# A change to a kernel

A Trainium2 kernel in raw Bass. Each change is traced through the code before it is run; then its result is given, and at the end why.

## The inputs

From the reference program:

~~~python
D_MODEL = 1024
BATCH = 1
SEQ = 512
DEPTH = 2
DEC_BATCH = 8
DEC_SEQ = 16
PAST_LEN = 1024
CHUNK = 64
A_HEADS = 16
A_HEAD_DIM = 64
A_WIDTH = A_HEADS * A_HEAD_DIM
A_DECAY_RANK = 64
A_ICLR_RANK = 64
A_GATE_RANK = 128
A_COLS = 3 * A_WIDTH + A_DECAY_RANK + A_ICLR_RANK + A_GATE_RANK
A_GN_EPS = 64e-5
B_HEADS = 4
B_KEY_DIM = 256
B_VAL_DIM = 512
B_QK_WIDTH = B_HEADS * B_KEY_DIM
B_V_WIDTH = B_HEADS * B_VAL_DIM
B_COLS = 2 * B_QK_WIDTH + 2 * B_V_WIDTH
GATE_COLS = 2 * D_MODEL
IN_COLS = A_COLS + B_COLS + GATE_COLS
FFN_HIDDEN = 4 * D_MODEL
ROPE_BASE = 10000.0
NORM_EPS = 1e-6
kernel_name = 'hybrid_rwkv7_retention_streaming_encoder_step'
_drawn_inputs = setup_inputs
def setup_inputs(seed: int = 0) -> dict:
    key = jax.random.key(seed)
    ks = jax.random.split(key, 32)
    f32 = jnp.float32
    def nrm(i, shape, scale):
        return jax.random.normal(ks[i], shape, f32) * scale
    return {
        'x_prompt': nrm(0, (BATCH, SEQ, D_MODEL), 1.0),
        'x_sample': nrm(1, (DEC_BATCH, DEC_SEQ, D_MODEL), 1.0),
        'state_shift': nrm(2, (DEPTH, DEC_BATCH, A_COLS), 1.0),
        'state_rwkv': nrm(3, (DEPTH, DEC_BATCH, A_HEADS, A_HEAD_DIM, A_HEAD_DIM), 0.3),
        'state_ret': nrm(4, (DEPTH, DEC_BATCH, B_HEADS, B_KEY_DIM, B_VAL_DIM), 0.3),
        'c_prompt': nrm(5, (BATCH, D_MODEL), 1.0),
        'c_sample': nrm(6, (DEC_BATCH, D_MODEL), 1.0),
        'ada_w': nrm(7, (DEPTH, D_MODEL, 6 * D_MODEL), 0.5 * D_MODEL ** -0.5),
        'ada_b': nrm(8, (DEPTH, 6 * D_MODEL), 0.02),
        'norm_pre': 1.0 + nrm(9, (DEPTH, 2, D_MODEL), 0.02),
        'norm_post': 1.0 + nrm(10, (DEPTH, 2, D_MODEL), 0.02),
        'w_in': nrm(11, (DEPTH, D_MODEL, IN_COLS), D_MODEL ** -0.5),
        'a_mu': jax.random.uniform(ks[12], (DEPTH, A_COLS), f32, 0.0, 1.0),
        'a_w0': jax.random.uniform(ks[13], (DEPTH, A_WIDTH), f32, -6.0, -1.0),
        'a_w2': nrm(14, (DEPTH, A_DECAY_RANK, A_WIDTH), 0.1),
        'a_a0': nrm(15, (DEPTH, A_WIDTH), 0.1),
        'a_a2': nrm(16, (DEPTH, A_ICLR_RANK, A_WIDTH), 0.5 * A_ICLR_RANK ** -0.5),
        'a_g2': nrm(17, (DEPTH, A_GATE_RANK, A_WIDTH), A_GATE_RANK ** -0.5),
        'a_kk': 0.85 + nrm(18, (DEPTH, A_WIDTH), 0.05),
        'a_ka': 1.0 + nrm(19, (DEPTH, A_WIDTH), 0.05),
        'a_rk': nrm(20, (DEPTH, A_HEADS, A_HEAD_DIM), 0.1),
        'a_ln_w': 1.0 + nrm(21, (DEPTH, A_WIDTH), 0.02),
        'a_ln_b': nrm(22, (DEPTH, A_WIDTH), 0.02),
        'w_branch_a': nrm(23, (DEPTH, A_WIDTH, D_MODEL), A_WIDTH ** -0.5),
        'w_branch_b': nrm(24, (DEPTH, B_V_WIDTH, D_MODEL), B_V_WIDTH ** -0.5),
        'w_out': nrm(25, (DEPTH, D_MODEL, D_MODEL), D_MODEL ** -0.5),
        'w_ffn_up': nrm(26, (DEPTH, D_MODEL, FFN_HIDDEN), D_MODEL ** -0.5),
        'w_ffn_down': nrm(27, (DEPTH, FFN_HIDDEN, D_MODEL), FFN_HIDDEN ** -0.5),
    }
def setup_inputs(seed=0):
    import zlib
    import numpy as np
    out = dict(_drawn_inputs(seed))
    spreads = {}
    factors = {'norm_post': 4.794, 'a_ln_w': 8.0, 'a_ln_b': 8.0}
    for name, (base, spread) in spreads.items():
        noise = np.random.default_rng([zlib.crc32(name.encode()), seed]).standard_normal(out[name].shape)
        drawn = base * np.exp(spread * noise) if base else spread * noise
        out[name] = __import__('jax').numpy.asarray(drawn.astype(out[name].dtype))
    for name, factor in factors.items():
        out[name] = (out[name] * factor).astype(out[name].dtype)
    return out
~~~

## The kernel

This version passes the check below. Parts that the changes do not touch are left out, as marked.

~~~python
import numpy as np
import concourse.bass as bass
from concourse import mybir
from contextlib import ExitStack
F32 = mybir.dt.float32
F32R = mybir.dt.float32r
ACT = mybir.ActivationFunctionType
ALU = mybir.AluOpType
D = 1024
DEPTH = 2
SEQ, DEC_B, DEC_T, PAST = 512, 8, 16, 1024
TOK = SEQ + DEC_B * DEC_T
HALF = TOK // 2
NBLK = TOK // 128
PB = SEQ // 128
KD = D // 128
A_COLS, B_COLS = 3328, 6144
A_T = A_COLS // 128
# ... lines 19 to 25 left out
NSTREAM = 1 + DEC_B
SCR = 20508
C_ID, C_BD, C_ONE = 0, 128, 256
C_SU, C_SUS, C_IU, C_IUS = 384, 512, 640, 768
C_LC = 896
C_HM = C_LC + 64 * LEVELS
C_EP = C_HM + 2
# ... lines 33 to 39 stand in the diff
K_QD = K_MS + RH * 128
K_KP = K_QD + RH * DEC_T
K_KS = K_KP + RH * PB
NC2 = K_KS + RH * 2
def shape_constants():
# ... lines 45 to 58 left out
        at = C_LC if lv == 0 else C_LC + 64 + 64 * lv
# ... lines 60 to 66 left out
    reset = np.ones(TOK, np.float32)
    reset[0:SEQ:128] = 0
    reset[SEQ::DEC_T] = 0
# ... lines 70 to 75 stand in the diff
    ang = (inv.astype(np.float32)[:, None] * pos[None, :]).astype(np.float32).astype(np.float64)
    k[:, K_COS:K_COS + TOK], k[:, K_SIN:K_SIN + TOK] = np.cos(ang), np.sin(ang)
# ... lines 78 to 93 left out
FILLS = ["fa"] + [f"f{p}" for p in range(PAIRS)] + ["fz"]
OWN_TILES = dict(zip(FILLS, [2] + [7] * (PAIRS - 1) + [10, 3]))
POINTS = {"in": 2, "v": 1, "s": 1, "y": 1, "x": 1, "t": 1, "z": 1, "lt": 0, "la": 2, "lb": 2, "uw": 2, "ca": 1, "cb": 1, "pre": 1, "post": 2, "end": 99}
def filler(l, name):
    g = number_jobs()[0][l, name]
    first = sum(OWN_TILES[n] for n in FILLS[:FILLS.index(name)])
# ... lines 100 to 103 left out
def jobs_of_layer():
    jobs = [("lora", 2, 8, "a"), ("rkv0", 3, 8, "a")]
    jobs += [(n, OWN_TILES[n] + 3 * (n[1].isdigit() and int(n[1]) < PAIRS - 1), 8, "a") for n in FILLS]
    jobs.append(("ba", 8, 8, "v"))
    for h in range(RH):
        jobs.append((f"bb{h}", 8, 4, "v"))
    jobs.append(("out", 8, 8, "v"))
    for f in range(8):
        jobs.append((f"up{f}", 4, 8, "a"))
        jobs.append((f"down{f}", 8, 4, "v"))
    return jobs
# ... lines 115 to 129 left out
STAGES = {
# ... lines 131 to 149 left out
    "ac_rt": [f"a{i}" for i in range(8)] + ["sd0", "sd1", "e0", "sd2", "e1", "sd3", "e2", "e3", "hi0", "hi1", "hi2", "sq4", "sd4", "sp0", "e4",
# ... lines 151 to 156 stand in the diff
    out = []
    for j in range(5):
        out += [f"hx{tag}.{j}"] * (j < 4) + [f"h{tag}.{j - 1}"] * (j > 0)
    return out
def count_marks(head, tail):
    out = []
    for l in range(DEPTH):
        out += [(l, n) for n in head(l)]
        out += [(l, n) for n in tail(l)]
# ... lines 166 to 179 stand in the diff
    PEV, VEV, ACV = marks_pe(), marks_ve(), marks_ac()
    def freed(g, by):
        return FREED_BY[:g].count(by)
    with ExitStack() as ctx:
        def sb(name, cols, dt=F32):
            return ctx.enter_context(nc.sbuf_tensor(name, [128, cols], dt))
        def sem(name):
            return ctx.enter_context(nc.semaphore(name))
# ... lines 188 to 190 left out
        c1 = sb("c1", NC1)
        par = sb("par", 162)
        mod = sb("mod", 48 * NSTREAM)
        mulp = sb("mulp", 4 * 8 * NSTREAM)
        nsh = sb("nsh", A_T * NSTREAM)
# ... lines 196 to 201 stand in the diff
            return buf[:].rearrange("p (t n) -> p t n", n=n)
# ... lines 203 to 206 left out
        ident, bones, ones = c1[:, C_ID:C_ID + 128], c1[:, C_BD:C_BD + 128], c1[:, C_ONE:C_ONE + 128]
        MOD = mod[:].rearrange("p (t s) -> p t s", s=NSTREAM)
        MUL = mulp[:].rearrange("p (w t s) -> p w t s", w=4, s=NSTREAM)
        NSH = nsh[:].rearrange("p (t s) -> p t s", s=NSTREAM)
        PSH = psh[:].rearrange("p (t s) -> p t s", s=DEC_B)
        P_ADA, P_PRE, P_POST, P_MU = 0, 48, 64, 80
        P_W0, P_A0, P_KK, P_KA, P_RK, P_LW, P_LB = (106 + 8 * i for i in range(7))
        def cut(at, cols, n=None):
            v = scr[:, at:at + cols]
# ... lines 216 to 222 stand in the diff
        RS, at3 = cut(at3, TOK)
# ... lines 224 to 230 stand in the diff
        RR, at = cut(at, 2 * TOK, TOK)
        KR2 = [cut(2 * TOK, 2 * d, d)[0] for d in (2 * TOK, 3 * TOK)]
        lam, at = cut(at, TOK)
        cu, at = cut(at, TOK)
        t1, at = cut(at, TOK)
        BO, at = cut(at, 2 * TOK, TOK)
        yb, at = cut(at, TOK)
        sc, at = cut(at, 2 * NBLK * 512)
# ... lines 239 to 245 left out
        XTF, at = cut(at, 2 * NBLK * 128, 128)
        TOKB, at = cut(at, NBLK * 512, 128)
        Z_, at = cut(at, 2 * NBLK * 64, 64)
        WT, at = cut(at, PB * 128, 128)
        U, at = cut(at, NBLK * 128, 128)
        T1 = U.rearrange("p t (q n) -> p (t q) n", n=64)
        SS, at = cut(at, 64)
        SSF, at = cut(at, 64)
        SPO, at = cut(at, 128)
        SU, at = cut(at, 128)
        PCS, at = cut(at, 2 * DEC_B, DEC_B)
        FP, at = cut(at, 2 * PB, PB)
        EM, at = cut(at, 2 * PB, PB)
        MID, at = cut(at, PB)
        KR, at = cut(at, 2 * NBLK, 2)
        GR, at = cut(at, 2 * NBLK, 2)
        assert at <= SCR - 2 * TOK, at
        ZT, _ = cut(SCR - 2 * TOK, 2 * TOK, TOK)
        RAW = acc[:, 0:3 * TOK].rearrange("p (t n) -> p t n", n=TOK)
        SN = acc[:, 3 * TOK:3 * TOK + 512].rearrange("p (b n) -> p b n", n=128)
        QK, at = cut(0, 4 * TOK, TOK)
        VY, at = cut(at, 4 * TOK, TOK)
        SG, at = cut(at, 4 * TOK, TOK)
        VT, at = cut(at, NBLK * RV, RV)
        KP, at = cut(at, PB * RK, RK)
        PT, at = cut(at, 1280 + 128)
        YT, at = cut(at, 3 * RV, RV)
        SR, at = cut(at, 3 * 1024, 1024)
        C2, at = cut(at, 2 * TOK + 652 + DEC_T)
# ... lines 275 to 279 left out
        RQ = lw[:, 1920:1920 + NBLK + 1]
# ... lines 281 to 287 stand in the diff
        pe_mark, ve_mark, ac_mark = sem("pe_mark"), sem("ve_mark"), sem("ac_mark")
        stage_sem = {n: sem(n) for n in STAGES}
        gate_first = [sem("gate_first0"), sem("gate_first1")]
        ya_hi, ya_lo, gate_in = sem("ya_hi"), sem("ya_lo"), [sem("gate_in0"), sem("gate_in1")]
        ve_order, ac_order = sem("ve_order"), sem("ac_order")
        w_in = [sem("w_in0"), sem("w_in1")]
        hi_done, lo_done, mm_done = sem("hi_done"), sem("lo_done"), sem("mm_done")
        psum_read_a, psum_read_v = sem("psum_read_a"), sem("psum_read_v")
        tmp_used, relu_done, sq_done, up_sq = sem("tmp_used"), sem("relu_done"), sem("sq_done"), sem("up_sq")
        const_in, par_in, ada_in, x_in, ret_in, rw_in, lw_in, m_in, x_back = (
            sem("const_in"), sem("par_in"), [sem("ada_in0"), sem("ada_in1")], sem("x_in"), sem("ret_in"), sem("rw_in"),
            sem("lw_in"), sem("m_in"), sem("x_back"))
# ... lines 300 to 305 stand in the diff
            sem("x_out"), sem("m_out"), sem("rw_out"), sem("sh_out"), sem("y_out"), sem("kp_out"))
        zero_done = sem("zero_done")
# ... lines 308 to 319 left out
        up_v = io["w_ffn_up"].rearrange("l (k p) (c n) -> l c p k n", p=128, n=128)
        down_v = io["w_ffn_down"].rearrange("l (f k p) (c n) -> l f c p k n", p=128, k=4, n=128)
# ... lines 322 to 328 stand in the diff
            if name == "rkv0":
# ... lines 330 to 334 left out
            if name in FILLS:
                _, kind, i = filler(l, name)[i]
# ... lines 337 to 349 left out
        def job_tiles(eng, l, name, tile, peel=0):
            g0 = START[l, name]
            n = dict((j[0], j[1]) for j in jobs_of_layer())[name]
            if n < 8 or name in FILLS or name == "ba":
                for i in range(n):
                    tile(g0 + i, i, (g0 + i) % 2)
                return
            for i in range(peel):
                tile(g0 + i, i, (g0 + i) % 2)
            with eng.Fori(peel // 2, n // 2) as turn:
                for s in range(2):
                    tile(turn * 2 + (g0 + s), turn * 2 + s, (g0 + s) % 2)
# ... lines 362 to 364 left out
        def part_of(l, name, emit, each=1):
            tiles_, units = units_in(name)
            at_ = [0]
            def point(where):
                count = POINTS[where if where in POINTS else where.rstrip("0123456789")] * each
# ... lines 370 to 378 left out
        def wait_mark(eng, which, *key):
            s_, v_ = {"pe": (pe_mark, PEV), "ve": (ve_mark, VEV), "ac": (ac_mark, ACV)}[which]
            eng.wait_ge(s_, v_[key])
# ... lines 382 to 384 left out
        def _(sp):
            def load_tile(l, name):
                kt = dict((j[0], j[2]) for j in jobs_of_layer())[name]
                def tile(g, i, s):
                    if isinstance(g, int) and g - 4 in spilled:
                        f, place = spilled[g - 4]
                        sp.wait_ge(psum_read_a, freed(g - 3, "a"))
                        sp.dma_start(scratch["z"][place], ZT[:, f % 2]).then_inc(z_out[f % 2], 16)
                    if not isinstance(g, int) or g >= 2:
                        sp.wait_ge(lo_done, g - 1)
                    if name == "ba" and i >= 2:
                        sp.wait_ge(psum_read_v, freed(g - 1, "v"))
                        sp.dma_start(ZT[:, i % 2], scratch["z"][GATE0 + i]).then_inc(gate_in[i % 2], 16)
                    sp.dma_start(WR[:, s, 0:kt], weight_of(l, name, i)).then_inc(w_in[s], 16)
                job_tiles(sp, l, name, tile, 4 if name[0] == "b" else 2)
# ... lines 400 to 405 left out
            sp.dma_start(c1[:], io["const1"]).then_inc(const_in, 16)
# ... lines 407 to 433 stand in the diff
                    src = io[nm][l]
                    src = src.rearrange("a b -> (a b)") if len(src.shape) == 2 else src
                    n = src.shape[0] // 128
                    po.dma_start(PR[r0:r0 + n, col:col + 128], src.rearrange("(t n) -> t n", n=128)).then_inc(par_in, 16)
                po.dma_start(lw[0:64, 0:D], io["a_w2"][l]).then_inc(lw_in, 16)
                po.dma_start(lw[64:128, 0:D], io["a_a2"][l]).then_inc(lw_in, 16)
                po.dma_start(lw[:, D:2 * D], io["a_g2"][l]).then_inc(lw_in, 16)
                if l:
                    wait_mark(po, "ve", l - 1, "x2")
                    wait_mark(po, "pe", l - 1, "ffn")
                po.dma_start(SHR[0:DEC_B, :], io["state_shift"][l]).then_inc(shr_in, 16)
                if l == 0:
                    wait_mark(po, "ac", 0, "x4")
# ... lines 447 to 520 left out
                for t in range(KD):
                    po.wait_ge(psum_read_v, freed(START[l, f"bb{RH - 1}"] + t, "v"))
                    po.dma_start(MS[:, t], scratch["m"][:, t]).then_inc(m_in, 16)
# ... lines 524 to 538 stand in the diff
            def mark(ins, *key):
                mark_n[0] += 1
                assert PEV[key] == mark_n[0], (key, mark_n)
                ins.then_inc(pe_mark, 1)
            def mm(out, lhsT, rhs, start=True, stop=True):
                return pe.matmul(out, lhsT, rhs, start=start, stop=stop, skip_group_check=True)
            def tr(out, in_):
                n = in_.shape[0]
                return pe.transpose(out, in_, c1[0:n, C_ID:C_ID + n])
# ... lines 548 to 550 left out
                    pe.wait_ge(psum_read_v, freed(g, "v"))
# ... lines 552 to 558 stand in the diff
                def operand(k, part):
# ... lines 560 to 581 left out
                def tile(g, i, s):
                    if parts and isinstance(i, int) and i < 2:
                        return
                    pe.wait_ge(lo_done, g + 1)
                    if not isinstance(i, int) or i >= 2:
                        pe.wait_ge(psum_read_a if by == "a" else psum_read_v, i + (freed(g0, by) - 1))
                    elif behind:
                        psum_clear(g - 1)
                    for k in range(kt):
                        if name[:2] == "do" and isinstance(i, int) and i == 0:
# ... lines 592 to 598 stand in the diff
                        last = mm(ps[:, bank + hf, 0:HALF], mat, src[:, i, HALF * hf:HALF * hf + HALF], i == 0, i == n - 1)
# ... lines 600 to 614 left out
            def units_of(l, name, each=1):
                g0, units = START[l, name], units_in(name)[1]
# ... lines 617 to 975 left out
            def norm_sums(l, name, wait, src):
                for j in range(4):
                    wait_mark(pe, "ac", l, f"{wait}.{j}")
                    for i in (2 * j, 2 * j + 1):
                        for hf in range(2):
                            last = mm(ps[:, hf, 0:HALF], ones, src[:, i, HALF * hf:HALF * hf + HALF], i == 0, i == KD - 1)
# ... lines 982 to 998 stand in the diff
                    for b in range(NBLK):
                        if b == 4:
                            wait_mark(pe, "ac", l, "x0")
                        for k in range(KD):
                            last = tr(ps[:, 2 * (b % 4) + k // 4, 128 * (k % 4):128 * (k % 4) + 128], XR[:, b, 128 * k:128 * k + 128])
# ... lines 1004 to 1032 stand in the diff
                pe.wait_ge(lw_in, 48 * (l + 1))
                point = units_of(l, "fa")
# ... lines 1035 to 1042 left out
                point("end")
                wait_stage(pe, "ac_ch", PAIRS * l + PAIRS - 1, "sout")
# ... lines 1045 to 1062 stand in the diff
            for b in range(NBLK):
                if b == 4:
                    wait_mark(pe, "ac", DEPTH - 1, "o0")
# ... lines 1066 to 1069 left out
        def _(ac):
            mark_n, order_n = [0], [0]
            def do(out, in_, f=ACT.Copy, **kw):
                order_n[0] += 1
                ac.activation(out, in_, f, **kw).then_inc(ac_order, 1)
                ac.wait_ge(ac_order, order_n[0])
            def mark(*key):
                mark_n[0] += 1
                assert ACV[key] == mark_n[0], (key, mark_n)
                ac.sem_inc(ac_mark, 1)
            def split(g, s, kt):
                ac.wait_ge(w_in[s], (g - s) * 8 + 16)
# ... lines 1082 to 1088 stand in the diff
                    par_ = i % 2 if isinstance(i, int) else (s - g0) % 2
                    if FREED_BY[g0] == "a":
# ... lines 1091 to 1096 left out
                        else:
                            if i + t0 >= 2:
                                ac.wait_ge(tmp_used, i + t0 - 1)
# ... lines 1100 to 1112 stand in the diff
                        split(g + 2, s, KT[g + 2])
# ... lines 1114 to 1116 left out
            def job_tiles_ve(eng, l, name, tile):
                g0 = START[l, name]
# ... lines 1119 to 1156 left out
            def evictions_of(l, name):
                tiles_ = filler(l, name)
                def beside(i, q):
                    if q == 3:
                        g, kind, o = tiles_[i]
                        if kind == "rkv":
                            ac.wait_ge(mm_done, g + 1)
                            ac.activation(halves(RAW[:, o]), two_banks(0), ACT.Copy).then_inc(psum_read_a, 1)
                        else:
                            f = l * SPILLED + o
                            if f >= 2:
                                ac.wait_ge(z_out[f % 2], 16 * (f // 2))
                            ac.wait_ge(mm_done, g + 1)
                            fn = ACT.Sigmoid if o >= Z_ALL else ACT.Silu if o % 12 >= 8 else ACT.Copy
                            ac.activation(halves(ZT[:, f % 2]), two_banks(0), fn).then_inc(psum_read_a, 1)
                        split_next(g, g % 2)
# ... lines 1173 to 1175 left out
                def beside(i, q):
                    if q == units - 1:
                        split_next(g0 + i, (g0 + i) % 2)
# ... lines 1179 to 1317 left out
            def retention(l, h):
# ... lines 1319 to 1416 left out
                point("end")
# ... lines 1418 to 1450 stand in the diff
                gemm(l, "lora")
                wait_mark(ac, "ve", l, "lora")
# ... lines 1453 to 1468 left out
                for t in range(4, 8):
                    wait_stage(ac, "ve_gn", PAIRS * l + t, "ya")
                    do(H[0][:, t], ACC[:, t])
                    ac.sem_inc(ya_hi, 1)
                for h in range(RH):
                    retention(l, h)
                gemm(l, f"bb{RH - 1}")
                for j in range(4):
# ... lines 1477 to 1498 stand in the diff
                mark(DEPTH - 1, f"o{b}")
        @block.vector
        def _(ve):
# ... lines 1502 to 1508 left out
            stt = lambda o, a, s, b, o0, o1: after(ve.scalar_tensor_tensor(o, a, s, b, o0, o1))
            MUL_, ADD, SUB = ALU.mult, ALU.add, ALU.subtract
            def mark(*key):
                mark_n[0] += 1
                assert VEV[key] == mark_n[0], (key, mark_n)
                ve.sem_inc(ve_mark, 1)
# ... lines 1515 to 1524 left out
            def gemm(l, name, beside=None):
                g0 = START[l, name]
# ... lines 1527 to 1546 left out
                def both(g, i, s):
                    tile(g, i, s)
                    split_next(g, s)
                    if beside:
                        beside(i)
# ... lines 1552 to 1563 left out
            def variance(l, tag, pe_name):
                wait_mark(ve, "pe", l, pe_name)
# ... lines 1566 to 1569 left out
            def by_stream(a):
# ... lines 1571 to 1578 stand in the diff
                        tt(S1[:, two], X[:, two], RS[:, None, :].to_broadcast([128, 2, TOK]), MUL_)
                        tt(by_stream(S1[:, two]), by_stream(S1[:, two]), of_stream(MUL[:, 2 * w, two]), MUL_)
                        tt(by_stream(S1[:, two]), by_stream(S1[:, two]), of_stream(MOD[:, 24 * w + 2 * j:24 * w + 2 * j + 2]), ADD)
                        mark(l, f"hx{tag}.{j}")
                    if j:
                        wait_mark(ve, "ac", l, f"hi{tag}.{j - 1}")
                        two = slice(2 * j - 2, 2 * j)
                        tt(H[1][:, two], S1[:, two], H[0][:, two].bitcast(F32), SUB)
                        mark(l, f"h{tag}.{j - 1}")
# ... lines 1588 to 1611 left out
            def low_parts_of(l, name):
                tiles_ = filler(l, name)
                def beside(i, q):
                    if q == 1 and to_split:
                        g = to_split.pop()
                        split_next(g, g % 2)
                    if q == 3:
                        to_split.append(tiles_[i][0])
# ... lines 1620 to 1847 left out
            def retention(l, h):
# ... lines 1849 to 1941 left out
                point("end")
            split(0, 0, 8)
# ... lines 1944 to 1958 stand in the diff
                token_shift(ZL[:, 1], 25, t1)
                mark(l, "lora")
# ... lines 1961 to 1985 left out
                ve.wait_ge(m_in, 32 * KD * (l + 1))
# ... lines 1987 to 1991 left out
                for j in range(4):
# ... lines 1993 to 1995 left out
                    mark(l, f"mg{j}")
                    if j:
# ... lines 1998 to 2009 stand in the diff
        'w_branch_a', 'w_branch_b', 'w_out', 'w_ffn_up', 'w_ffn_down']
_OUTS = [(1, SEQ, D), (DEC_B, DEC_T, D), (DEPTH, 1, A_COLS), (DEPTH, 1, 16, 64, 64), (DEPTH, 1, RH, RK, RV),
         (DEPTH, DEC_B, A_COLS), (DEPTH, DEC_B, 16, 64, 64), (DEPTH, DEC_B, RH, RK, RV)]
def program(nc, shapes):
    io = {n: nc.dram_tensor(f"in_{n}_dram", s, F32, kind="ExternalInput").ap() for n, s in shapes.items()}
    outs = [nc.dram_tensor(f"out_{i}_dram", s, F32, kind="ExternalOutput").ap() for i, s in enumerate(_OUTS)]
# ... lines 2016 to 2027 left out
~~~

## The check

Each version is built for the chip and then run in the instruction-level simulator with its race detector on. The run must end, and the outputs must be finite and agree with the reference within bounds. A version can fail by a data race, a semaphore race, a deadlock, NaN or inf, wrong values, a read of memory that it has not written, or a refusal by the build. The simulator fills memory that was never written with NaN and refuses most reads of bytes that still belong to an earlier tile.

## Change 1, to the kernel above

~~~diff
--- before.py
+++ after.py
@@ -33,7 +33,8 @@
 C_RM = C_EP + 2
 C_PM = C_RM + TOK
 C_EPS = C_PM + 128
-NC1 = C_EPS + 1
+C_SEL = C_EPS + 1
+NC1 = C_SEL + NSTREAM
 K_COS, K_SIN = 0, TOK
 K_MW = 2 * TOK
 K_MS = K_MW + RH * SEQ
@@ -70,6 +71,7 @@
     c[:, C_RM:C_RM + TOK] = reset
     c[:, C_PM:C_PM + 128] = i[:, None] % 64 == i[None, :] % 64
     c[:, C_EPS] = EPS
+    c[:, C_SEL:C_SEL + NSTREAM] = i[:, None] % 32 == np.arange(NSTREAM)[None, :]
     k = np.zeros((128, NC2), np.float32)
     inv = np.float32(10000.0) ** (-np.linspace(0.0, 1.0, RK // 2, dtype=np.float32))
     pos = np.concatenate([np.arange(SEQ), PAST + np.tile(np.arange(DEC_T), DEC_B)]).astype(np.float32)
@@ -151,6 +153,14 @@
                                             "hi3", "sp1", "hi4"],
     "ve_ro": ["rope"],
 }
+ADA_N = 256
+ADA_LAYER = 6 * D // ADA_N
+ADA_FIRST = 2 * D // ADA_N
+ADA_OUT = (0, 0, 2, 2, 2, 2, 2, 2)
+ADA_SUMS, ADA_POST, ADA_PRE = 1, 5, 1
+ADA_FFN = (0, 3, 3, 3, 3, 3, 3, 3)
+ADA_AHEAD = ADA_FIRST + sum(ADA_OUT)
+assert ADA_AHEAD + ADA_SUMS + ADA_POST + ADA_PRE + sum(ADA_FFN) == 2 * ADA_LAYER
 def four(name):
     return [f"{name}.{j}" for j in range(4)]
 def pre_marks(tag):
@@ -166,14 +176,14 @@
     assert len(set(out)) == len(out)
     return {k: n + 1 for n, k in enumerate(out)}
 def marks_pe():
-    return count_marks(lambda l: ["par", "ct"] + [f"x{b}" for b in range(NBLK)] * (l == 0) + ["shr", "n0"],
+    return count_marks(lambda l: ["par"] + (["ct"] + [f"x{b}" for b in range(NBLK)]) * (l == 0) + ["shr", "n0"],
                        lambda l: ["nsh", "mix", "n1", "ffn"] + [f"o{b}" for b in range(NBLK)] * (l == DEPTH - 1))
 def marks_ve():
-    return count_marks(lambda l: ["mod", "var0"] + pre_marks("0") + ["lora"],
+    return count_marks(lambda l: ["var0"] + pre_marks("0") + ["lora"],
                        lambda l: ["mg0", "mg1", "ms0", "mg2", "ms1", "mg3", "ms2", "ms3", "varm"] + four("xm") + ["x1", "var1"] + pre_marks("1") + ["varf"] + four("xf") + ["x2"])
 def marks_ac():
-    return count_marks(lambda l: ["silu", "par", "ct"] + [f"x{b}" for b in range(NBLK)] * (l == 0) + ["mod"] + four("sq0") + ["sd0"] + four("hi0") + ["lora"],
-                       lambda l: ["mh0", "mh1", "mh2", "mh3", "nsh"] + four("sqm") + ["sdm"] + four("sq1") + ["sd1"] + four("hi1") + four("sqf") + ["sdf"] + [f"o{b}" for b in range(NBLK)] * (l == DEPTH - 1))
+    return count_marks(lambda l: ["silu"] * (l == 0) + ["par"] + (["ct"] + [f"x{b}" for b in range(NBLK)]) * (l == 0) + four("sq0") + ["sd0", "mod"] + four("hi0") + ["lora"],
+                       lambda l: ["mh0", "mh1", "mh2", "mh3", "nsh"] + ["mod1"] * (l == 0) + four("sqm") + ["sdm"] + four("sq1") + ["sd1"] + four("hi1") + ["mod2"] * (l == 0) + four("sqf") + ["sdf"] + [f"o{b}" for b in range(NBLK)] * (l == DEPTH - 1))
 def build(nc, io, outs, scratch):
     START, FREED_BY, KT = number_jobs()
     TILES = len(FREED_BY)
@@ -196,6 +206,7 @@
         psh = sb("psh", A_T * DEC_B)
         lw = sb("lw", 2 * D)
         acc = sb("acc", KD * TOK)
+        ct = sb("ct", 8 * 32)
         scr = sb("scr", SCR)
         ps = ctx.enter_context(nc.psum_tensor("ps", [128, 8, 512], F32))
         def tiles(buf, n=TOK):
@@ -216,7 +227,6 @@
             return (v.rearrange("p (t n) -> p t n", n=n) if n else v), at + cols
         X, at = cut(0, KD * TOK, TOK)
         S1, at = cut(at, KD * TOK, TOK)
-        AW, _ = cut(at, 2 * 4096)
         XR, at2 = cut(at, NBLK * D, D)
         TM, at3 = cut(at, 2 * TOK, TOK)
         FT, at3 = cut(at3, 2 * TOK, TOK)
@@ -224,7 +234,19 @@
         at4 = 2 * KD * TOK + 8192
         PR, at4 = cut(at4, 256)
         CR, at4 = cut(at4, D)
-        CT, at4 = cut(at4, 8 * NSTREAM, NSTREAM)
+        CT = ct[:].rearrange("p (k n) -> p k n", n=32)
+        AWS, at4 = cut(2 * KD * TOK + 3200, 2 * KD * ADA_N, KD * ADA_N)
+        NSR, at4 = cut(at4, 7 * 128)
+        TM0, _ = cut(2 * KD * TOK, KD * ADA_N)
+        assert at4 <= 2 * KD * TOK + 8192
+        ROW, _ = cut(SCR - 2 * ADA_N, 2 * ADA_N, ADA_N)
+        def first_tile(n):
+            at_ = KD * ADA_N * (n % 5)
+            if n % 5 < 2:
+                return acc[:, at_:at_ + KD * ADA_N]
+            return (AWS[:, 1], AWS[:, 0], TM0)[n % 5 - 2]
+        def ada_tile(m):
+            return (first_tile(m) if m < ADA_FIRST else AWS[:, m % 2]).rearrange("p (k n) -> p k n", n=ADA_N)
         ZL, at = cut(0, 2 * TOK, TOK)
         kk, at = cut(at, TOK)
         ic, at = cut(at, TOK)
@@ -281,7 +303,6 @@
         HEAD_CONSTS = ((0, K_MW, SEQ), (512, K_MS, 128), (640, K_QD, DEC_T), (656, K_KP, PB), (660, K_KS, 2))
         H_MW, H_MS, H_QD, H_KP, H_KS = (C2[:, 2 * TOK + a:2 * TOK + a + n] for a, _, n in HEAD_CONSTS)
         cosT, sinT = C2[:, 0:TOK], C2[:, TOK:2 * TOK]
-        NSR, _ = cut(2 * KD * TOK + 3200, A_COLS)
         SHR, _ = cut(KD * TOK, A_COLS)
         MS, _ = cut(2 * KD * TOK, KD * TOK, TOK)
         G1, _ = cut(KD * TOK, KD * TOK, TOK)
@@ -300,6 +321,7 @@
         sr_in = [sem(f"sr_in{i}") for i in range(3)]
         sr_out = [sem(f"sr_out{i}") for i in range(3)]
         shr_in = sem("shr_in")
+        ada_first, ct_zero = [sem(f"ada_first{n}") for n in range(ADA_FIRST)], sem("ct_zero")
         ada_used, ada_row, ada_turned = sem("ada_used"), sem("ada_row"), sem("ada_turned")
         z_out, qk_in, vg_in, sg_in = [sem("z_out0"), sem("z_out1")], sem("qk_in"), sem("vg_in"), sem("sg_in")
         x_out, m_out, rw_out, sh_out, y_out, kp_out = (
@@ -322,7 +344,7 @@
         ba_v = io["w_branch_a"].rearrange("l (k p) (c n) -> l c p k n", p=128, n=128)
         bb_v = io["w_branch_b"].rearrange("l (f k p) (c n) -> l f c p k n", p=128, k=4, n=128)
         out_v = io["w_out"].rearrange("l (k p) (c n) -> l c p k n", p=128, n=128)
-        ada_v = io["ada_w"].rearrange("l (k p) (c n) -> l c p k n", p=128, n=512)
+        ada_v = io["ada_w"].rearrange("l (k p) (c n) -> l c p k n", p=128, n=ADA_N)
         def weight_of(l, name, i):
             if name == "lora":
                 return w_in_v[l, 24 + i]
@@ -407,27 +429,30 @@
             sp.dma_start(XR[:, 0:PB], io["x_prompt"][0].rearrange("(b p) n -> p b n", p=128)).then_inc(x_in, 16)
             sp.dma_start(XR[:, PB], io["x_sample"].rearrange("b t n -> (b t) n")).then_inc(x_in, 16)
             for l in range(DEPTH):
-                load_tile(l, "lora")
-                if l:
-                    wait_mark(sp, "ve", l - 1, "x2")
-                    sp.wait_ge(sh_out, 32 * l)
-                else:
-                    wait_mark(sp, "pe", l, "x4")
-                for n in range(12):
-                    m = 12 * l + n
-                    if m >= 2:
-                        sp.wait_ge(ada_used, m - 1)
-                    sp.dma_start(AW[:, 4096 * (n % 2):4096 * (n % 2) + 4096].rearrange("p (k n) -> p k n", k=8), ada_v[l, n]
-                                 ).then_inc(ada_in[n % 2], 16)
-                for name, *_ in jobs_of_layer()[1:]:
+                if l == 0:
+                    load_tile(l, "lora")
+                    for n in range(ADA_FIRST):
+                        if n == 3:
+                            wait_mark(sp, "pe", 0, "x4")
+                        if n >= 5:
+                            sp.wait_ge(ada_used, n - 4)
+                        sp.dma_start(ada_tile(n), ada_v[0, n]).then_inc(ada_first[n], 16)
+                for name, *_ in jobs_of_layer()[l == 0:]:
                     load_tile(l, name)
         @block.gpsimd
         def _(po):
+            def ada_load(m):
+                if m >= ADA_FIRST + 2:
+                    po.wait_ge(ada_used, m - 1)
+                l_, n = divmod(m, ADA_LAYER)
+                po.dma_start(ada_tile(m), ada_v[l_, n]).then_inc(ada_in[m % 2], 16)
+            po.memset(ct[:], 0.0).then_inc(ct_zero, 1)
             for l in range(DEPTH):
                 if l:
                     wait_mark(po, "ve", l - 1, "mg3")
-                po.dma_start(CR[0:1, :], io["c_prompt"]).then_inc(par_in, 16)
-                po.dma_start(CR[1:NSTREAM, :], io["c_sample"]).then_inc(par_in, 16)
+                else:
+                    po.dma_start(CR[0:1, :], io["c_prompt"]).then_inc(par_in, 16)
+                    po.dma_start(CR[1:NSTREAM, :], io["c_sample"]).then_inc(par_in, 16)
                 rows = [(0, "ada_b", 0), (48, "norm_pre", 0), (64, "norm_post", 0), (80, "a_mu", 0)]
                 rows += [(8 * j, nm, 128) for j, nm in enumerate(["a_w0", "a_a0", "a_kk", "a_ka", "a_rk", "a_ln_w", "a_ln_b"])]
                 for r0, nm, col in rows:
@@ -524,15 +549,23 @@
                     po.dma_start(G1[:, t], scratch["z"][Z_ALL + t]).then_inc(m_in, 16)
                 wait_mark(po, "ve", l, "mg3")
                 po.dma_start(X, scratch["x"]).then_inc(x_back, 16)
+                if l == 0:
+                    for m in range(ADA_FIRST, ADA_AHEAD + 2):
+                        ada_load(m)
                 wait_mark(po, "ac", l, "nsh")
-                po.dma_start(outs[2][l], NSR[0:1, :]).then_inc(sh_out, 16)
-                po.dma_start(outs[5][l], NSR[1:NSTREAM, :]).then_inc(sh_out, 16)
+                for g in range(4):
+                    n = min(7, A_T - 7 * g) * 128
+                    po.dma_start(outs[2][l][:, 896 * g:896 * g + n], NSR[32 * g:32 * g + 1, 0:n]).then_inc(sh_out, 16)
+                    po.dma_start(outs[5][l][:, 896 * g:896 * g + n], NSR[32 * g + 1:32 * g + NSTREAM, 0:n]).then_inc(sh_out, 16)
+                if l == 0:
+                    for m in range(ADA_AHEAD + 2, 2 * ADA_LAYER):
+                        ada_load(m)
             for b in range(NBLK):
                 wait_mark(po, "ac", DEPTH - 1, f"o{b}")
                 dst = outs[0][0, 128 * b:128 * b + 128] if b < PB else outs[1].rearrange("b t n -> (b t) n")
                 po.dma_start(dst, XR[:, b]).then_inc(y_out, 16)
             po.wait_ge(y_out, 16 * NBLK)
-            po.wait_ge(sh_out, 32 * DEPTH)
+            po.wait_ge(sh_out, 128 * DEPTH)
         @block.tensor
         def _(pe):
             mark_n = [0]
@@ -552,7 +585,34 @@
             def operand_of(name, k, part):
                 in_r = k < 4 if name == "ba" else int(name[2:]) % 2 if name[:2] == "bb" else name[:2] == "do"
                 return (R if in_r else H)[part][:, k]
-            def gemm(l, name, parts=()):
+            ada_n, to_turn = [0], []
+            def ada_turn():
+                m = to_turn.pop()
+                pe.wait_ge(ada_row, m + 1)
+                if m == 32:
+                    wait_mark(pe, "ac", 0, "mod2")
+                for j in range(2):
+                    t = 2 * (m % ADA_LAYER) + j
+                    last = mm(ps[:, 6, NSTREAM * t:NSTREAM * t + NSTREAM], ROW[:, m % 2, 128 * j:128 * j + 128], c1[:, C_SEL:C_SEL + NSTREAM])
+                last.then_inc(ada_turned, 1)
+            def ada(count):
+                for m in range(ada_n[0], ada_n[0] + count):
+                    if m < ADA_FIRST:
+                        pe.wait_ge(ada_first[m], 16)
+                    else:
+                        pe.wait_ge(ada_in[m % 2], 16 * ((m - ADA_FIRST) // 2 + 1))
+                    if m >= 2:
+                        pe.wait_ge(ada_row, m - 1)
+                    w = ada_tile(m)
+                    for k in range(KD):
+                        g = 32 * (k % 4)
+                        last = mm(ps[g:g + 32, 4 + m % 2, 0:ADA_N], CT[:, k], w[:, k], k < 4, k >= 4)
+                    last.then_inc(ada_used, 1)
+                    if to_turn:
+                        ada_turn()
+                    to_turn.append(m)
+                ada_n[0] += count
+            def gemm(l, name, parts=(), beside=None):
                 g0 = START[l, name]
                 kt = dict((j[0], j[2]) for j in jobs_of_layer())[name]
                 by = FREED_BY[g0]
@@ -592,7 +652,12 @@
                             pe.wait_ge(tmp_used, 32 * l + 4 * int(name[-1]) + k + 1)
                         last = step(s, k)
                     last.then_inc(mm_done, 1)
-                job_tiles(pe, l, name, tile, 2)
+                if beside:
+                    for i in range(8):
+                        tile(g0 + i, i, (g0 + i) % 2)
+                        beside(i)
+                else:
+                    job_tiles(pe, l, name, tile, 2)
             def channel_sums(mat, src, n, bank):
                 for hf in range(2):
                     for i in range(n):
@@ -982,17 +1047,17 @@
                 mark(last, l, name)
             pe.wait_ge(const_in, 16)
             for l in range(DEPTH):
-                pe.wait_ge(par_in, 13 * 16 * (l + 1))
+                pe.wait_ge(par_in, 16 * (13 + 11 * l))
                 if l:
                     wait_mark(pe, "ve", l - 1, "varf")
                 tr(ps[:, 0, 0:106], PR[0:106, 0:128])
                 last = tr(ps[:, 0, 106:162], PR[0:56, 128:256])
                 mark(last, l, "par")
-                wait_mark(pe, "ac", l, "silu")
-                for k in range(KD):
-                    last = tr(ps[:, 2, NSTREAM * k:NSTREAM * k + NSTREAM], CR[0:NSTREAM, 128 * k:128 * k + 128])
-                mark(last, l, "ct")
                 if l == 0:
+                    wait_mark(pe, "ac", l, "silu")
+                    for k in range(KD):
+                        last = tr(ps[:, 2, NSTREAM * k:NSTREAM * k + NSTREAM], CR[0:NSTREAM, 128 * k:128 * k + 128])
+                    mark(last, l, "ct")
                     pe.wait_ge(x_in, 32)
                     wait_mark(pe, "ac", l, "par")
                     wait_mark(pe, "ac", l, "ct")
@@ -1004,29 +1069,14 @@
                         mark(last, l, f"x{b}")
                     wait_mark(pe, "ac", l, "x4")
                 wait_mark(pe, "ac", l, "par")
-                wait_mark(pe, "ac", l, "ct")
-                for n in range(13):
-                    m = 12 * l + n
-                    if n < 12:
-                        pe.wait_ge(ada_in[n % 2], 16 * (6 * l + n // 2 + 1))
-                        if n >= 2:
-                            pe.wait_ge(ada_row, m - 1)
-                        a = AW[:, 4096 * (n % 2):4096 * (n % 2) + 4096].rearrange("p (k n) -> p k n", k=8)
-                        for k in range(KD):
-                            last = mm(ps[0:NSTREAM, 5 + n % 2, :], CT[:, k], a[:, k], k == 0, k == KD - 1)
-                        last.then_inc(ada_used, 1)
-                    if n:
-                        pe.wait_ge(ada_row, m)
-                        for j in range(4):
-                            t = 4 * (n - 1) + j
-                            last = tr(ps[:, 7, NSTREAM * t:NSTREAM * t + NSTREAM], CR[0:NSTREAM, 512 * ((n - 1) % 2) + 128 * j:512 * ((n - 1) % 2) + 128 * j + 128])
-                        last.then_inc(ada_turned, 1)
                 pe.wait_ge(shr_in, 16 * (l + 1))
                 for t in range(A_T):
                     last = tr(ps[:, 2, 8 * t:8 * t + 8], SHR[0:DEC_B, 128 * t:128 * t + 128])
                 mark(last, l, "shr")
-                wait_mark(pe, "ac", l, "mod")
                 norm_sums(l, "n0", "sq0", S1)
+                if l == 0:
+                    ada(ADA_FIRST)
+                    ada_turn()
                 gemm(l, "lora", [(l, f"h0.{j}") for j in range(4)])
                 gemm(l, "rkv0")
                 wait_mark(pe, "ac", l, "lora")
@@ -1045,18 +1095,30 @@
                 for h in range(RH):
                     retention(l, h)
                 gemm(l, f"bb{RH - 1}", [(RH * l + RH - 1, "lo4")] * 2)
-                gemm(l, "out", [(l, f"ms{j}") for j in range(4)])
+                gemm(l, "out", [(l, f"ms{j}") for j in range(4)], (lambda i: ada(ADA_OUT[i])) if l == 0 else None)
                 psum_clear(START[l, "up0"])
                 for t in range(A_T):
-                    last = tr(ps[0:NSTREAM, t // 4, 128 * (t % 4):128 * (t % 4) + 128], NSH[:, t])
+                    g, j = 32 * (t // 7), t % 7
+                    last = mm(ps[g:g + NSTREAM, 2 + j // 4, 128 * (j % 4):128 * (j % 4) + 128], NSH[:, t], ident)
                 mark(last, l, "nsh")
-                wait_mark(pe, "ac", l, "nsh")
+                if l == 0:
+                    ada_turn()
+                    ada(ADA_SUMS)
                 norm_sums(l, "mix", "sqm", ACC)
+                if l == 0:
+                    ada(ADA_POST)
                 wait_mark(pe, "ve", l, "varm")
                 norm_sums(l, "n1", "sq1", S1)
+                if l == 0:
+                    ada(ADA_PRE)
+                wait_mark(pe, "ac", l, "nsh")
                 for f in range(8):
+                    if l == 0:
+                        ada(ADA_FFN[f])
                     gemm(l, f"up{f}", [(l, f"h1.{j}") for j in range(4)] if f == 0 else ())
                     gemm(l, f"down{f}")
+                if l == 0:
+                    ada_turn()
                 psum_clear(START[l, "down7"] + 8)
                 norm_sums(l, "ffn", "sqf", ACC)
             wait_mark(pe, "ve", DEPTH - 1, "x2")
@@ -1082,7 +1144,21 @@
                 if not isinstance(g, int) or g >= 2:
                     ac.wait_ge(mm_done, g - 1)
                 ac.activation(WH[:, s, 0:kt], WR[:, s, 0:kt], ACT.Copy).then_inc(hi_done, 1)
-            def gemm(l, name):
+            ada_n = [0]
+            def ada_rows(count):
+                for m in range(ada_n[0], ada_n[0] + count):
+                    ac.wait_ge(ada_used, m + 1)
+                    if m >= 2:
+                        ac.wait_ge(ada_turned, m - 1)
+                    do(ROW[:, m % 2], ps[:, 4 + m % 2, 0:ADA_N])
+                    ac.sem_inc(ada_row, 1)
+                ada_n[0] += count
+            def modulation(first, end):
+                ac.wait_ge(ada_turned, end)
+                t0, t1_ = (2 * (m % ADA_LAYER) for m in (first, end - 1))
+                cols = slice(NSTREAM * t0, NSTREAM * (t1_ + 2))
+                do(mod[:, cols], ps[:, 6, cols])
+            def gemm(l, name, beside=None):
                 g0, n, kt = START[l, name], *next((j[1], j[2]) for j in jobs_of_layer() if j[0] == name)
                 t0 = 32 * l + (4 * int(name[2:]) if name[:2] == "up" else 0)
                 def tile(g, i, s):
@@ -1100,13 +1176,18 @@
                             ac.activation(halves(TM[:, par_]), src, ACT.Relu).then_inc(psum_read_a, 1)
                             ac.wait_ge(psum_read_a, freed(g, "a") + 1)
                             ac.activation(R[0][:, i], TM[:, par_], ACT.Square).then_inc(up_sq, 1)
-                job_tail(l, name, tile)
-            def job_tail(l, name, tile):
+                job_tail(l, name, tile, beside)
+            def job_tail(l, name, tile, beside):
                 g0 = START[l, name]
                 def both(g, i, s):
                     tile(g, i, s)
                     split_next(g, s)
-                job_tiles_ve(ac, l, name, both)
+                if beside:
+                    for i in range(8):
+                        both(g0 + i, i, (g0 + i) % 2)
+                        beside(i)
+                else:
+                    job_tiles_ve(ac, l, name, both)
             def split_next(g, s):
                 if isinstance(g, int):
                     if g + 2 < TILES:
@@ -1418,33 +1499,29 @@
             split(0, 0, 8)
             split(1, 1, 8)
             for l in range(DEPTH):
-                ac.wait_ge(par_in, 13 * 16 * (l + 1))
-                do(CR[0:NSTREAM, :], CR[0:NSTREAM, :], ACT.Silu)
-                mark(l, "silu")
+                ac.wait_ge(par_in, 16 * (13 + 11 * l))
+                if l == 0:
+                    do(CR[0:NSTREAM, :], CR[0:NSTREAM, :], ACT.Silu)
+                    mark(l, "silu")
                 wait_mark(ac, "pe", l, "par")
                 do(par[:], ps[:, 0, 0:162])
                 mark(l, "par")
-                wait_mark(ac, "pe", l, "ct")
-                do(CT, ps[:, 2, 0:72].rearrange("p (k s) -> p k s", s=NSTREAM))
-                mark(l, "ct")
                 if l == 0:
+                    wait_mark(ac, "pe", l, "ct")
+                    ac.wait_ge(ct_zero, 1)
+                    do(CT[:, :, 0:NSTREAM], ps[:, 2, 0:72].rearrange("p (k s) -> p k s", s=NSTREAM))
+                    mark(l, "ct")
                     for b in range(NBLK):
                         wait_mark(ac, "pe", l, f"x{b}")
                         do(X[:, :, 128 * b:128 * b + 128], ps[:, 2 * (b % 4):2 * (b % 4) + 2, :].rearrange("p a (t n) -> p (a t) n", n=128))
                         mark(l, f"x{b}")
-                for n in range(12):
-                    m = 12 * l + n
-                    ac.wait_ge(ada_used, m + 1)
-                    if n >= 2:
-                        ac.wait_ge(ada_turned, m - 1)
-                    do(CR[0:NSTREAM, 512 * (n % 2):512 * (n % 2) + 512], ps[0:NSTREAM, 5 + n % 2, :])
-                    ac.sem_inc(ada_row, 1)
-                ac.wait_ge(ada_turned, 12 * (l + 1))
-                do(mod[:], ps[:, 7, 0:432])
-                mark(l, "mod")
                 wait_mark(ac, "pe", l, "shr")
                 do(psh[:], ps[:, 2, 0:208])
                 norm(l, X, S1, "0")
+                if l == 0:
+                    ada_rows(ADA_FIRST)
+                modulation(ADA_LAYER * l, ADA_LAYER * 2 if l else ADA_FIRST)
+                mark(l, "mod")
                 high_part(l, "0", START[l, "lora"])
                 ac.wait_ge(x_out, 16 * (l + 1))
                 wait_mark(ac, "ve", l, "h0.3")
@@ -1477,22 +1554,35 @@
                     wait_mark(ac, "ve", l, f"mg{j}")
                     do(H[0][:, 2 * j:2 * j + 2], ACC[:, 2 * j:2 * j + 2])
                     mark(l, f"mh{j}")
-                gemm(l, "out")
+                gemm(l, "out", (lambda i: ada_rows(ADA_OUT[i])) if l == 0 else None)
                 wait_mark(ac, "pe", l, "nsh")
-                do(NSR[0:NSTREAM, :], ps[0:NSTREAM].rearrange("p a n -> p (a n)")[:, 0:A_COLS])
+                if l:
+                    ac.wait_ge(sh_out, 128 * l)
+                do(NSR[0:105, :], ps[0:105, 2:4].rearrange("p a n -> p (a n)")[:, 0:896])
                 mark(l, "nsh")
+                if l == 0:
+                    modulation(ADA_FIRST, ADA_AHEAD)
+                    mark(l, "mod1")
                 ac.wait_ge(psum_read_v, freed(START[l, "up0"], "v"))
                 norm(l, S1, ACC, "m")
+                if l == 0:
+                    ada_rows(ADA_SUMS + ADA_POST)
                 norm(l, X, S1, "1", lambda j: wait_mark(ac, "ve", l, f"xm.{j}"))
                 high_part(l, "1", START[l, "up0"])
+                if l == 0:
+                    modulation(ADA_AHEAD, ADA_LAYER)
+                    mark(l, "mod2")
+                    ada_rows(ADA_PRE)
                 wait_mark(ac, "ve", l, "h1.3")
                 for f in range(8):
+                    if l == 0:
+                        ada_rows(ADA_FFN[f])
                     gemm(l, f"up{f}")
                     gemm(l, f"down{f}")
                 ac.wait_ge(psum_read_v, freed(START[l, "down7"] + 8, "v"))
                 norm(l, S1, ACC, "f")
             wait_mark(ac, "ve", DEPTH - 1, "x2")
-            ac.wait_ge(sh_out, 32 * DEPTH)
+            ac.wait_ge(sh_out, 128 * DEPTH)
             for b in range(NBLK):
                 wait_mark(ac, "pe", DEPTH - 1, f"o{b}")
                 do(XR[:, b], ps[:, 2 * (b % 4):2 * (b % 4) + 2, :].rearrange("p a n -> p (a n)"))
@@ -1571,8 +1661,21 @@
                 return a[:, :, SEQ:TOK].rearrange("p k (b t) -> p k b t", t=DEC_T)
             def of_stream(w):
                 return w[:, :, 1:NSTREAM, None].to_broadcast([128, 2, DEC_B, DEC_T])
-            def pre_norm(l, tag, w, pe_name):
+            ALL_SCALES = tuple((2 * w + post, 24 * w + 8 + 8 * post, (P_POST if post else P_PRE) + 8 * w, post) for w in range(2) for post in range(2))
+            def modulated(l, name, tiles_, scales):
+                wait_mark(ve, "ac", l, name)
+                a, b = tiles_
+                tt(MOD[:, a:b], MOD[:, a:b], par[:, P_ADA + a:P_ADA + b, None].to_broadcast([128, b - a, NSTREAM]), ADD)
+                for which, t, g, post in scales:
+                    gain = par[:, g:g + 8, None].to_broadcast([128, KD, NSTREAM])
+                    if post:
+                        tt(MUL[:, which], MOD[:, t:t + 8], gain, MUL_)
+                    else:
+                        stt(MUL[:, which], MOD[:, t:t + 8], 1.0, gain, ADD, MUL_)
+            def pre_norm(l, tag, w, pe_name, before=None):
                 variance(l, tag, pe_name)
+                if before:
+                    before()
                 for j in range(5):
                     if j < 4:
                         two = slice(2 * j, 2 * j + 2)
@@ -1944,15 +2047,8 @@
             split(1, 1, 8)
             ve.wait_ge(const_in, 16)
             for l in range(DEPTH):
-                wait_mark(ve, "ac", l, "mod")
-                tt(MOD, MOD, par[:, P_ADA:P_ADA + 48, None].to_broadcast([128, 48, NSTREAM]), ADD)
-                for w in range(2):
-                    npre = par[:, P_PRE + 8 * w:P_PRE + 8 * w + 8, None].to_broadcast([128, KD, NSTREAM])
-                    npost = par[:, P_POST + 8 * w:P_POST + 8 * w + 8, None].to_broadcast([128, KD, NSTREAM])
-                    stt(MUL[:, 2 * w], MOD[:, 24 * w + 8:24 * w + 16], 1.0, npre, ADD, MUL_)
-                    tt(MUL[:, 2 * w + 1], MOD[:, 24 * w + 16:24 * w + 24], npost, MUL_)
-                mark(l, "mod")
-                pre_norm(l, "0", 0, "n0")
+                scales = (((0, 16), ALL_SCALES[0:1]) if l == 0 else ((0, 48), ALL_SCALES))
+                pre_norm(l, "0", 0, "n0", lambda: modulated(l, "mod", *scales))
                 gemm(l, "lora")
                 ve.wait_ge(psum_read_a, freed(START[l, "rkv0"], "a"))
                 token_shift(ZL[:, 0], 24, t1)
@@ -1998,12 +2094,16 @@
                         low_part(j - 1)
                 low_part(3)
                 gemm(l, "out")
+                if l == 0:
+                    modulated(l, "mod1", (16, 40), ALL_SCALES[1:3])
                 ve.wait_ge(x_back, 16 * (l + 1))
                 post_norm(l, "m", 0, "mix", "x1")
                 pre_norm(l, "1", 1, "n1")
                 for f in range(8):
                     gemm(l, f"up{f}")
                     gemm(l, f"down{f}")
+                if l == 0:
+                    modulated(l, "mod2", (40, 48), ALL_SCALES[3:])
                 post_norm(l, "f", 1, "ffn", "x2")
 _INS = ['x_prompt', 'x_sample', 'state_shift', 'state_rwkv', 'state_ret', 'c_prompt', 'c_sample', 'ada_w', 'ada_b', 'norm_pre',
         'norm_post', 'w_in', 'a_mu', 'a_w0', 'a_w2', 'a_a0', 'a_a2', 'a_g2', 'a_kk', 'a_ka', 'a_rk', 'a_ln_w', 'a_ln_b',
~~~

### Trace

1. Hunks in order.
- Constants: `C_SEL` adds 9 columns with `i % 32 == s`. The ADA schedule is 8 first tiles, 12 in `out`, 1, 5, 1, then 21 in the FFN. Mark lists change.
- Buffers: `ct` has 256 columns; `AWS`, `TM0`, `ROW` and `ada_tile` are new; `NSR` moves; `AW` goes.
- Semaphores: `ada_first[8]` and `ct_zero`; `ada_v` is cut at 256.
- SP loads the first 8 tiles and Pool loads 8 to 47. `sh_out` becomes 128 per layer.
- PE: `ada`, `ada_turn`, `beside`, and `nsh` in banks 2 and 3. AC: `ada_rows`, `modulation`. VE: `modulated` in three parts.

2. Arithmetic of the product. For k=0..7 the output is `ps[32*(k%4):+32, 4+m%2, 0:256]`, with start for k<4. Each quadrant gets exactly two matmuls, k and k+4. The Trainium skill's PSUM page says `first_mm` clears a bank only on the quadrants written, so four starts in one bank do not disturb each other. `ROW` takes all 128 rows, and `C_SEL` sums rows s, 32+s, 64+s and 96+s. CT columns 9..31 are zero from the memset; AC waits `ct_zero`, and PE waits AC's `ct`. Values are right.

3. Space. S1 ends at 10240. AWS is 13440..17536, NSR 17536..18432, PR 18432..18688, CR ..19712 and ROW 19996..20508. The assertion holds with equality. Does a first tile hit XR (10240..15360)? Tiles 0 and 1 lie in `acc`, and tile 2 is AWS[:,1] at 15488, outside XR. Tiles 3 and 4 follow PE's `x4`, the last read of XR. Tiles 5, 6 and 7 wait `ada_used` 1, 2 and 3, which frees tiles 0, 1 and 2. Clear. Any use of FT in the left-out norm lines cannot be checked against `TM0`.

4. Pool loads. Tiles 8 and 9 have no wait of their own but follow VE `mg3`, after MS (10240..15360) was consumed and after the first tiles. Tile 10 waits `ada_used` 9 (tile 8 done), tile 21 waits 20, tile 22 waits 21 and tile 47 waits 46. Two slots by parity; each load follows the previous reader. PE expects `ada_in[m%2]` at 16*((m-8)//2+1): 16 for m=8, 32 for m=10, 320 for m=47. The next load of a parity follows the reader that waited for the preceding one. Clear.

5. `beside` in `out`. PE runs tile i then 0,0,2,...,2; AC runs the split for g+2 then the same counts. At m=8 `to_turn` is empty; at m=19 tile 18 is turned; `ada_turn()` after `nsh` gives `ada_turned` 20. AC row m wants `ada_turned` m-1, and PE at m wants `ada_row` m-1. Both are met by the preceding turn or copy. No cycle.

6. `nsh`. t=0..25 gives g=0,32,64,96, banks 2 and 3, last column 384. The last group has 5 blocks, columns 0..639. AC copies 105 rows by 896 columns; the gaps hold older PE data, so they are written. The DMAs take 896, 896, 896, 640 = 3328 columns. Eight DMAs give 128 per layer. AC waits `sh_out` before the second NSR write. PE's `nsh` wait now stands before the FFN; the work between uses banks 0, 1, 4, 5 and 6, so banks 2 and 3 stay still.

7. Marks. AC order is sq0, sd0, mod, hi0, then nsh, mod1, sqm, sdm, sq1, sd1, hi1, mod2, as listed. `par_in` is 13 then 24 DMAs. VE no longer marks `mod`, and PE no longer waits for it. Counts agree.

8. Bank 6 holds all turned columns. Is each AC copy ordered with neighbouring turns? First copy: `ada_turned` 8, and turn 8 comes much later in `out`. Layer 1: 48, the last turn. `mod1`: waits 20. Turn 20 waits `ada_row` 21, incremented by `ada_rows(ADA_SUMS + ADA_POST)`, which follows `modulation(ADA_FIRST, ADA_AHEAD)` on AC. Ordered.

9. `mod2` is `modulation(ADA_AHEAD, ADA_LAYER)`: it waits `ada_turned` 24 and reads bank 6 columns 360..431. Turn 24 runs inside `ada(ADA_POST)` at m=25, before PE's `n1` sums. The norm helper's body is left out, but the sums are needed for `sd1`, so turn 24 is ordered ahead.

10. Turn 25 runs in `ada(ADA_PRE)` at m=26, after PE's `n1`. Its wait is `pe.wait_ge(ada_row, 26)`. AC raises `ada_row` to 26 in `ada_rows(6)`, before norm 1, `high_part` and `mod2`. The extra wait is `if m == 32: wait_mark(pe, "ac", 0, "mod2")`, not reached at m=25. In the other direction, `mod2` needs only `ada_turned` 24, while turn 25 makes it 26. The printed lines show no edge from PE's work after `n1` back to AC before `mod2`.

11. Turn 25 has t=2 and 3, so it writes bank 6 columns 18..35 on all four quadrants. AC reads columns 360..431 of the same bank on all partitions. The bytes differ, so the m=32 guard protects data only. The PSUM page says a TensorE write and a ScalarE read of one bank and quadrant collide even at disjoint columns. Turn 26 is safe, since it needs `ada_row` 27, after `mod2`.

12. FFN remainder: tiles 27..47, three before each of up1..up7, with AC in the same order. The final turn gives 48. The left-out gemm bank choice could touch bank 6, but nothing printed shows it.

13. Deadlock, counts, space and values close on the printed lines. What remains is turn 25 against the `mod2` copy in bank 6: two engines, one bank, no order in either direction. It depends on bank-level detection because the bytes are disjoint, and on the unseen bodies adding no edge. The forecast is a bank conflict reported as a race, with real room for a pass.

Verdict before the run: it fails with a data race (chance of passing: 46 in 100).

### Result

The version failed with a data race.

~~~text
PsumBankConflict: PSUM bank conflict (core 0): Activation READ(ps) and the earlier PE WRITE(ps) both use PSUM bank 6, partitions 0-31, and nothing orders them: the earlier instruction is PE instruction #11014 and engine Activation is only synchronized with PE instructions through #11004.
Prior Instruction I-14611 :  PE Matmult out=[dt.float32@ps_set+3099:[[4096, 128], [1, 9]]] in=[dt.float32@c1_set+2117:[[2126, 128], [1, 9]], dt.float32@scr_set+20380:[[20508, 128], [1, 128]]] start_tensor_calc=True stop_tensor_calc=True tile_size=(128, 128) tile_position=(0, 0)  update:S[ada_turned]++1
Current Instruction I-34831 : ACT Activation wait:S[ada_turned]>=24 out=[dt.float32@mod_set+360:[[432, 128], [1, 72]]] in=[dt.float32@ps_set+3432:[[4096, 128], [1, 72]], 0, 1, 0] func=ActivationFunctionType.Copy  update:S[ac_order]++1
~~~

## Trying a fix

Steps 10 and 11 already found it. PE #11014 writes `ps_set+3099`, bank 6 columns 27 to 35, the second half of turn 25; ACT's `mod2` copy starts at +3432, column 360. #11004, ten matmuls earlier, fits the last `n1` sum. The `m == 32` guard comes seven turns late.

~~~diff
--- before.py
+++ after.py
@@ -590,5 +590,5 @@
                 m = to_turn.pop()
                 pe.wait_ge(ada_row, m + 1)
-                if m == 32:
+                if m == 25:
                     wait_mark(pe, "ac", 0, "mod2")
                 for j in range(2):
~~~

Turn 25 and all later turns follow the finished `mod2` copy; turn 24 precedes `n1`, which the copy already follows. AC reaches `mod2` without PE work after `n1`, since the high parts must precede `up0`, so no cycle is expected. Counts and space stay. The main risk is a hidden fault: the old SP wait on `sh_out` is gone, and layer 1 may overwrite `NSR` while its DMAs still read it. Chance of passing: 66 in 100.

The patched version passed the check.

The run confirms that holding turn 25 until `mod2` clears the conflict without a deadlock; the patched version was not run on a chip. It cures the fault: the copy completes before PE writes bank 6 again. It gives up the overlap of turn 25, and of PE's work behind it, with AC's second high part and `mod2`. The race feared over `NSR` was not reported. The copy that fills `NSR` again in layer 1 already waits at `ac.wait_ge(sh_out, 128 * l)`, as step 6 says. Whether other layer 1 writes reach those bytes of `scr` too early rests on left-out lines, and the run reported none.

## Why change 1 failed

By the message and the Trainium skill's PSUM page, disjoint columns of one bank and quadrant still collide. On trn2 an overlap raises `PSUM_COLLISION` and can spoil the ScalarE read, so `mod` could come out wrong on a chip (not run).

Before the change, each layer had one `mod` copy, after its last turn, and PE waited for that mark before going on. Splitting layer 0's copy left turns still to come, so with all turned columns in bank 6 each of its copies now needs an edge to the next turn.

The trace in hindsight. The forecast was right. Steps 10 and 11 decided it. Step 13's doubts are settled: the checker works by bank, and the left-out bodies add no ordering for this pair. Step 11 is wrong on one point, that the `m == 32` guard protects data. Every turn from 26 on already waits for an `ada_row` count that AC raises after `mod2`, so the guard at turn 32 adds no order. Step 9 relied on the unseen norm body, step 4 on unseen reads of `MS`, and step 12 on unseen gemm banks; the patched version passed with all three as they stand.

To carry over. When PE work is interleaved ahead of an AC copy from the same PSUM bank, check that the next PE write into that bank, in a quadrant that the copy reads, is ordered after the copy, directly or through other waits, even at disjoint columns. Here the guard stood at turn 32, while turn 25 was the write that nothing ordered.
